# A change to a kernel

A Trainium2 kernel in Tile. Each change is traced through the code before it is run; then its result is given, and at the end why.

## The inputs

From the reference program:

~~~python
D_MODEL = 2048
BATCH = 1
SEQ = 512
DEPTH = 1
CHUNK = 64
PLE_DIM = 256
D_MIX = D_MODEL
RET_WIDTH = D_MIX // 2
DIFF_WIDTH = D_MIX - RET_WIDTH
RET_HEADS = 8
RET_DV = RET_WIDTH // RET_HEADS
RET_DK = RET_DV // 2
DIFF_HEADS = 8
DIFF_DV = DIFF_WIDTH // DIFF_HEADS
DIFF_DH = DIFF_DV // 2
Q_BLOCK = 128
ROPE_BASE = 10000.0
EPS = 1e-6
RET_Q_COLS = RET_HEADS * RET_DK
RET_K_COLS = RET_HEADS * RET_DK
RET_V_COLS = RET_WIDTH
RET_G_COLS = RET_WIDTH
DIFF_Q_COLS = DIFF_HEADS * 2 * DIFF_DH
DIFF_K_COLS = DIFF_HEADS * 2 * DIFF_DH
DIFF_V_COLS = DIFF_WIDTH
DIFF_G_COLS = DIFF_WIDTH
D_IN = RET_Q_COLS + RET_K_COLS + RET_V_COLS + RET_G_COLS + DIFF_Q_COLS + DIFF_K_COLS + DIFF_V_COLS + DIFF_G_COLS
kernel_name = 'hybrid_retention_diffattn_layer'
F32 = jnp.float32
_first_inputs = setup_inputs
_narrow_inputs = setup_inputs
~~~

The reference program's inputs, by name, type and shape:

~~~text
x: float32 [1, 512, 2048]
p: float32 [1, 1, 512, 256]
attn_norm: float32 [1, 2048]
w_in: float32 [1, 2048, 7168]
ret_gn: float32 [1, 1024]
diff_qn: float32 [1, 64]
diff_kn: float32 [1, 64]
diff_lq1: float32 [1, 64]
diff_lk1: float32 [1, 64]
diff_lq2: float32 [1, 64]
diff_lk2: float32 [1, 64]
diff_subln: float32 [1, 128]
w_out: float32 [1, 2048, 2048]
ple_norm: float32 [1, 2048]
w_ple_gate: float32 [1, 2048, 2048]
w_ple_proj: float32 [1, 256, 2048]
~~~

## The kernel

This version passes the check below.

~~~python
from collections import defaultdict
from contextlib import ExitStack
from functools import partial
import numpy as np
import concourse.bass as bass
import concourse.tile as tile
from concourse import mybir
from concourse.masks import make_identity
from concourse._compat import with_exitstack
F32 = mybir.dt.float32
F32R = mybir.dt.float32r
AF = mybir.ActivationFunctionType
ALU = mybir.AluOpType
AX = mybir.AxisListType
P = 128
S = 512
D = 2048
KB = D // P
EPS = 1e-6
CW = 256
OFF_RQ, OFF_RK, OFF_RV, OFF_RG = 0, 512, 1024, 2048
OFF_DQ, OFF_DK, OFF_DV, OFF_DG = 3072, 4096, 5120, 6144
NEG = -1.0e30
AHEAD = 600
WARM = 8
SCORES = ((6, 10, 14, 18), (8, 12, 16, 20))
TURNS = ((9, 13, 17, 21), (11, 15, 19, 23))
VALUES = (23, 25)
NORMS = (26, 28)
QK = (4, 6)
def f(ap):
    return ap.bitcast(F32)
@with_exitstack
def tile_layer(
    ctx: ExitStack,
    tc: tile.TileContext,
    xT: bass.AP,
    pT: bass.AP,
    w_in: bass.AP,
    w_out: bass.AP,
    w_gate: bass.AP,
    w_proj: bass.AP,
    cols: bass.AP,
    lams: bass.AP,
    cosT: bass.AP,
    sinT: bass.AP,
    decay: bass.AP,
    outT: bass.AP,
):
    nc = tc.nc
    PSUM = bass.MemoryType.PSUM
    const = ctx.enter_context(tc.tile_pool(name="const", bufs=1))
    upool = ctx.enter_context(tc.tile_pool(name="upool", bufs=1))
    wpool = ctx.enter_context(tc.tile_pool(name="wpool", bufs=4))
    onp = ctx.enter_context(tc.tile_pool(name="onp", bufs=1))
    tmp = ctx.enter_context(tc.tile_pool(name="tmp", bufs=2))
    small = ctx.enter_context(tc.tile_pool(name="small", bufs=4))
    ps = ctx.enter_context(tc.tile_pool(name="ps", bufs=1, space=PSUM))
    def bank(tag, bufs, name):
        return ps.tile([P, S], F32, tag=tag, name=name, bufs=bufs)
    nc.scalar.preload_act_table_set("natural_log_exp_and_others")
    ident = const.tile([P, P], F32, name="ident")
    make_identity(nc, ident)
    ones = const.tile([P, P], F32R, name="ones")
    nc.vector.memset(f(ones), 1.0)
    bd = const.tile([P, P], F32R, name="bd")
    nc.vector.memset(f(bd), 0.0)
    nc.vector.memset(f(bd)[0:64, 0:64], 1.0)
    nc.vector.memset(f(bd)[64:128, 64:128], 1.0)
    ct = const.tile([P, 43], F32, name="ct")
    nc.sync.dma_start(ct, cols)
    g_attn, g_ple, g_ret = ct[:, 0:16], ct[:, 16:32], ct[:, 32:40]
    g_dk = ct[:, 41:42]
    eps1 = const.tile([P, 1], F32, name="eps1")
    nc.vector.memset(eps1, EPS)
    g_dq = const.tile([P, 1], F32, name="g_dq")
    nc.vector.tensor_scalar(g_dq, ct[:, 40:41], 0.125, None, ALU.mult)
    g_sub = const.tile([P, 1], F32, name="g_sub")
    nc.vector.tensor_scalar(g_sub, ct[:, 42:43], 0.8, None, ALU.mult)
    def split(hi, lo, src, gain=None):
        if gain is None:
            nc.scalar.activation(hi, src, AF.Copy)
            nc.vector.tensor_tensor(lo, src, f(hi), ALU.subtract)
        else:
            nc.scalar.activation(hi, src, AF.Copy, scale=gain)
            nc.vector.scalar_tensor_tensor(lo, src, gain, f(hi), ALU.mult, ALU.subtract)
    def mm3(out, ah, al, bh, bl, start, stop):
        nc.tensor.matmul(out, lhsT=ah, rhs=bh, start=start, stop=False, skip_group_check=True)
        nc.tensor.matmul(out, lhsT=ah, rhs=bl, start=False, stop=False, skip_group_check=True)
        nc.tensor.matmul(out, lhsT=al, rhs=bh, start=False, stop=stop, skip_group_check=True)
    def wchunk(wd, n0, nk, name):
        wv = wd.rearrange("(kb p) n -> p kb n", p=P)
        for k0 in range(0, nk, 4):
            kn = min(4, nk - k0)
            with tc.high_priority(offset=AHEAD):
                raw = wpool.tile([P, 4, CW], F32, tag="wraw", name=f"wr_{name}_{k0}", bufs=2)
                nc.sync.dma_start(raw[:, :kn, :], wv[:, k0:k0 + kn, n0:n0 + CW])
            for s in range(0, kn, 2):
                with tc.high_priority(offset=AHEAD):
                    wh = wpool.tile([P, 2, CW], F32R, tag="whi", name=f"wh_{name}_{k0 + s}")
                    wl = wpool.tile([P, 2, CW], F32R, tag="wlo", name=f"wl_{name}_{k0 + s}")
                    split(wh, wl, raw[:, s:s + 2, :])
                yield k0 + s, wh, wl
    def fm_products(acc, k, nk, wh, wl, mh, ml):
        for j in range(2):
            c = slice(j * P, (j + 1) * P)
            mm3(acc[j], wh[:, c], wl[:, c], mh[k], ml[k], k == 0, k == nk - 1)
    u_hi, u_lo = [], []
    def v_products(acc, k, wh, wl):
        for t in range(4):
            c = slice(t * P, (t + 1) * P)
            o = acc[t // 2][:, (t % 2) * CW:(t % 2 + 1) * CW]
            mm3(o, u_hi[k][:, c], u_lo[k][:, c], wh, wl, k == 0 and t % 2 == 0, k == KB - 1)
    agenda = defaultdict(list)
    clock = [0]
    def after(n, *todo):
        agenda[clock[0] + n].extend(todo)
    def tick():
        clock[0] += 1
        for step in agenda.pop(clock[0], ()):
            step()
    def run(job):
        for _ in job:
            tick()
    def flush():
        while agenda:
            tick()
    def proj_fm(wd, n0, nk, mh, ml, name, done, tag=("acc", 4)):
        acc = [bank(*tag, f"acc_{name}_{j}") for j in range(2)]
        for k0, wh, wl in wchunk(wd, n0, nk, name):
            for s in range(2):
                fm_products(acc, k0 + s, nk, wh[:, s, :], wl[:, s, :], mh, ml)
            if k0 + 2 < nk:
                yield
        done(acc)
        yield
    def proj_v(n0, name, done, tag=("acc", 4)):
        acc = [bank(*tag, f"acc_{name}_{j}") for j in range(2)]
        for k0, wh, wl in wchunk(w_in, n0, KB, name):
            for s in range(2):
                v_products(acc, k0 + s, wh[:, s, :], wl[:, s, :])
            if k0 + 2 < KB:
                yield
        done(acc)
        yield
    rcol = const.tile([P, 4], F32, name="rcol")
    R1 = const.tile([P, S], F32, name="R1")
    def split_v(acc, pool, name):
        vh = pool.tile([P, 4, CW], F32R, tag="vh", name=f"vh_{name}")
        vl = pool.tile([P, 4, CW], F32R, tag="vl", name=f"vl_{name}")
        for t in range(4):
            o = acc[t // 2][:, (t % 2) * CW:(t % 2 + 1) * CW]
            split(vh[:, t, :], vl[:, t, :], o, rcol[:, t:t + 1])
        return vh, vl
    def rsqrt(y, z, ss, scale):
        nc.scalar.activation(y, ss, AF.Ln, scale=scale)
        nc.scalar.activation(y, y, AF.Exp, scale=-0.5)
        nc.scalar.activation(z, y, AF.Square)
        nc.vector.scalar_tensor_tensor(z, ss, -0.5 * scale, z, ALU.mult, ALU.mult)
    def row_norm(ssum):
        def rms_inv(out, src, a, y, z):
            nc.vector.tensor_scalar(a, src, 1.0 / D, EPS, ALU.mult, ALU.add)
            rsqrt(y, z, a, 1.0)
            nc.vector.scalar_tensor_tensor(out, z, 1.5, y, ALU.add, ALU.mult)
        sh = tmp.tile([P, S], F32R, tag="hi", name="s1h", bufs=1)
        sl = tmp.tile([P, S], F32R, tag="lo", name="s1l", bufs=1)
        split(sh, sl, ssum)
        pc = bank("tp", 1, "rc_ps")
        for t in range(4):
            c = slice(t * P, (t + 1) * P)
            nc.tensor.matmul(pc[:, 2 * t:2 * t + 2], lhsT=sh[:, c], rhs=ones[:, 0:2],
                             start=True, stop=False, skip_group_check=True)
            nc.tensor.matmul(pc[:, 2 * t:2 * t + 2], lhsT=sl[:, c], rhs=ones[:, 0:2],
                             start=False, stop=True, skip_group_check=True)
        pr = bank("o", 1, "r1_ps")
        nc.tensor.matmul(pr, lhsT=ones, rhs=sh, start=True, stop=False)
        nc.tensor.matmul(pr, lhsT=ones, rhs=sl, start=False, stop=True)
        rms_inv(rcol, pc[:, 0:8].rearrange("p (t two) -> p t two", two=2)[:, :, 0],
                *(small.tile([P, 4], F32, tag="sts", name=f"rc{i}") for i in range(3)))
        rms_inv(R1, pr, tmp.tile([P, S], F32, tag="t0", name="r1a"),
                tmp.tile([P, S], F32, tag="y", name="r1y", bufs=1),
                tmp.tile([P, S], F32, tag="sq", name="r1z"))
    def squares(src, eps, name, pool=tmp, bufs=1):
        sq = pool.tile([P, S], F32, tag="sq", name=f"sq_{name}", bufs=2)
        nc.scalar.activation(sq, src, AF.Square)
        sh = pool.tile([P, S], F32R, tag="hi", name=f"sqh_{name}", bufs=bufs)
        sl = pool.tile([P, S], F32R, tag="lo", name=f"sql_{name}", bufs=bufs)
        nc.scalar.activation(sh, sq, AF.Identity, bias=eps)
        nc.vector.scalar_tensor_tensor(sl, sq, eps, f(sh), ALU.add, ALU.subtract)
        return sq, sh, sl
    def normed(t, sq, sel, width, tag, name, cut=None):
        z, sh, sl = sq
        ss = bank(tag, 1, f"ss_{name}")
        nc.tensor.matmul(ss, lhsT=sel, rhs=sh, start=True, stop=False)
        nc.tensor.matmul(ss, lhsT=sel, rhs=sl, start=False, stop=True)
        y = tmp.tile([P, S], F32, tag="y", name=f"y_{name}", bufs=1)
        rsqrt(y, z, ss, 1.0 / width)
        if cut is not None:
            nc.vector.scalar_tensor_tensor(y, ss, cut, y, ALU.is_lt, ALU.mult)
        nc.vector.tensor_tensor(t, t, y, ALU.mult)
        nc.vector.scalar_tensor_tensor(t, z, 1.5, t, ALU.add, ALU.mult)
    with ExitStack() as st:
        xp = st.enter_context(tc.tile_pool(name="xp", bufs=1))
        ssum = xp.tile([P, S], F32, name="ssum")
        warm = bank("tp", 1, "warm")
        wide = xp.tile([P, S], F32R, name="wide")
        nc.vector.memset(f(wide), 1.0)
        for _ in range(WARM):
            nc.tensor.matmul(warm, lhsT=wide[:, :P], rhs=wide, start=True, stop=True)
        start = [[bank(*tag, f"acc_{name}0_{j}") for j in range(2)]
                 for tag, name in ((("acc", 4), "dv"), (("sc", 2), "dq"))]
        for k in range(KB):
            xt = xp.tile([P, S], F32, tag=f"xt{k}", name=f"xt{k}")
            nc.sync.dma_start(xt, xT[k * P:(k + 1) * P, :])
            if k % 2 == 0:
                raw, wh, wl = ([wpool.tile([P, 2, CW], dt, tag=tag, name=f"{tag}{i}_{k}", bufs=n)
                                for i in range(2)] for tag, dt, n in
                               (("wraw", F32, 2), ("whi", F32R, 4), ("wlo", F32R, 4)))
            for i, off in enumerate((OFF_DV, OFF_DQ)):
                nc.sync.dma_start(raw[i][:, k % 2, :], w_in[k * P:(k + 1) * P, off:off + CW])
            uh = upool.tile([P, S], F32R, tag=f"uh{k}", name=f"uh{k}")
            ul = upool.tile([P, S], F32R, tag=f"ul{k}", name=f"ul{k}")
            split(uh, ul, xt, g_attn[:, k:k + 1])
            u_hi.append(uh)
            u_lo.append(ul)
            for i in range(2):
                split(wh[i][:, k % 2, :], wl[i][:, k % 2, :], raw[i][:, k % 2, :])
            v_products(start[0], k, wh[0][:, k % 2, :], wl[0][:, k % 2, :])
            fm_products(start[1], k, KB, wh[1][:, k % 2, :], wl[1][:, k % 2, :], u_hi, u_lo)
            sq = ssum if k == 0 else tmp.tile([P, S], F32, tag="sq", name=f"xsq{k}")
            nc.scalar.activation(sq, xt, AF.Square)
            if k:
                nc.vector.tensor_tensor(ssum, ssum, sq, ALU.add)
        row_norm(ssum)
    lt = const.tile([P, 4, 64], F32, name="lt")
    nc.sync.dma_start(lt, lams)
    lsum = const.tile([P, 2], F32, name="lsum")
    lpr = const.tile([P, 2, 64], F32, name="lpr")
    nc.vector.tensor_tensor(lpr[:, 0, :], lt[:, 0, :], lt[:, 1, :], ALU.mult)
    nc.vector.tensor_tensor(lpr[:, 1, :], lt[:, 2, :], lt[:, 3, :], ALU.mult)
    nc.vector.tensor_reduce(lsum, lpr, AX.X, ALU.add)
    lexp = const.tile([P, 2], F32, name="lexp")
    nc.scalar.activation(lexp, lsum, AF.Exp)
    lam = const.tile([P, 1], F32, name="lam")
    nc.vector.tensor_tensor(lam, lexp[:, 0:1], lexp[:, 1:2], ALU.subtract)
    nc.vector.tensor_scalar(lam, lam, 0.2, None, ALU.add)
    coef = const.tile([P, 2], F32, name="coef")
    labs = const.tile([P, 1], F32, name="labs")
    nc.vector.scalar_tensor_tensor(labs, lam, -1.0, lam, ALU.mult, ALU.max)
    nc.vector.tensor_scalar(labs, labs, 1.0, None, ALU.max)
    nc.vector.reciprocal(coef[:, 0:1], labs)
    nc.vector.scalar_tensor_tensor(coef[:, 1:2], lam, -1.0, coef[:, 0:1], ALU.mult, ALU.mult)
    eps_d = const.tile([P, 1], F32, name="eps_d")
    nc.vector.tensor_scalar(eps_d, coef[:, 0:1], coef[:, 0:1], EPS, ALU.mult, ALU.mult)
    nc.vector.tensor_scalar(eps_d, eps_d, 2.0**-62, None, ALU.max)
    thr = const.tile([P, 1], F32, name="thr")
    nc.vector.tensor_scalar(thr, coef[:, 0:1], 0.5, 2.0**64, ALU.min, ALU.mult)
    nc.vector.tensor_scalar(thr, thr, thr, None, ALU.mult)
    on_d = [onp.tile([P, S], F32, tag=f"ond{h}", name=f"ond{h}") for h in range(8)]
    A0, A1 = slice(0, 64), slice(64, 128)
    with ExitStack() as st:
        dp = st.enter_context(tc.tile_pool(name="dp", bufs=2))
        def stack_q(t, h):
            qa = dp.tile([P, S], F32R, tag="qa", name=f"qa{h}")
            qb = dp.tile([P, S], F32R, tag="qb", name=f"qb{h}")
            nc.scalar.activation(qa[A0], t[A0], AF.Copy, scale=g_dq[A0])
            nc.scalar.activation(qb[A1], t[A1], AF.Copy, scale=g_dq[A1])
            nc.vector.scalar_tensor_tensor(qa[A1], t[A0], g_dq[A0], f(qa)[A0], ALU.mult, ALU.subtract)
            nc.vector.scalar_tensor_tensor(qb[A0], t[A1], g_dq[A1], f(qb)[A1], ALU.mult, ALU.subtract)
            return qa, qb
        def stack_k(t, h):
            k0 = dp.tile([P, S], F32R, tag="k0", name=f"k0{h}")
            k1 = dp.tile([P, S], F32R, tag="k1", name=f"k1{h}")
            kl = dp.tile([P, S], F32R, tag="kl", name=f"kl{h}")
            nc.scalar.activation(k0[A0], t[A0], AF.Copy, scale=g_dk[A0])
            nc.scalar.activation(k1[A1], t[A1], AF.Copy, scale=g_dk[A1])
            nc.vector.tensor_copy(k0[A1], f(k0)[A0])
            nc.vector.tensor_copy(k1[A0], f(k1)[A1])
            nc.vector.scalar_tensor_tensor(kl[A0], t[A0], g_dk[A0], f(k0)[A0], ALU.mult, ALU.subtract)
            nc.vector.scalar_tensor_tensor(kl[A1], t[A1], g_dk[A1], f(k1)[A1], ALU.mult, ALU.subtract)
            return k0, k1, kl
        def diff_steps(h, pair):
            own = {}
            j = h % 2
            def scores(b):
                qa, qb = pair["q", j]
                k0, k1, kl = pair["k", j]
                L = (b + 1) * P
                c = slice(b * P, (b + 1) * P)
                sts = small.tile([P, 4], F32, tag="sts", name=f"sts{h}_{b}")
                pt = [dp.tile([P, S], F32, tag=f"p{i}", name=f"p{i}_{h}_{b}") for i in range(2)]
                for i, (qs, ks, half) in enumerate(((qa, k0, A0), (qb, k1, A1))):
                    sc = bank("sc", 2, f"sc{h}_{b}_{i}")[:, :L]
                    nc.tensor.matmul(sc, lhsT=qs[:, c], rhs=ks[:, :L], start=True, stop=False)
                    nc.tensor.matmul(sc, lhsT=qs[half, c], rhs=kl[half, :L], start=False, stop=True)
                    nc.vector.memset(sc[A0, L - 64:L], NEG)
                    nc.vector.tensor_reduce(sts[:, i:i + 1], sc, AX.X, ALU.max, negate=True)
                    nc.scalar.activation(pt[i][:, :L], sc, AF.Exp, bias=sts[:, i:i + 1],
                                         accum_out=sts[:, 2 + i:3 + i])
                rs = small.tile([P, 2], F32, tag="rs", name=f"rs{h}_{b}")
                nc.vector.reciprocal(rs, sts[:, 2:4])
                nc.vector.tensor_tensor(rs, rs, coef, ALU.mult)
                nc.scalar.activation(pt[0][:, :L], pt[0][:, :L], AF.Copy, scale=rs[:, 0:1])
                nc.vector.scalar_tensor_tensor(pt[0][:, :L], pt[1][:, :L], rs[:, 1:2], pt[0][:, :L],
                                               ALU.mult, ALU.add)
                own[b] = pt[0]
            def turn(b):
                if b == 0:
                    own["ath"] = dp.tile([P, 13 * P], F32R, tag="ath", name=f"ath{h}")
                    own["atl"] = dp.tile([P, 13 * P], F32R, tag="atl", name=f"atl{h}")
                L = (b + 1) * P
                tr = bank("tp", 1, f"tr{h}_{b}")
                for kb in range(b + 1):
                    nc.tensor.transpose(tr[:, kb * P:(kb + 1) * P], own[b][:, kb * P:(kb + 1) * P], ident)
                trv = tr[:, :L].rearrange("p (k q) -> p k q", q=P)
                hv, lv = (own[n].rearrange("p (x q) -> p x q", q=P)[:, b:b + 3 * b + 1:3, :]
                          for n in ("ath", "atl"))
                split(hv, lv, trv)
            def values():
                vh, vl = pair["v"]
                o = bank("o", 1, f"od{h}")
                hc = slice(j * P, (j + 1) * P)
                for kb in range(4):
                    c = slice((kb * 3 + kb) * P, (kb * 3 + 4) * P)
                    mm3(o[:, kb * P:], vh[:, kb, hc], vl[:, kb, hc], own["ath"][:, c], own["atl"][:, c],
                        kb == 0, kb == 3)
                nc.scalar.activation(on_d[h], o, AF.Copy)
                own["sq"] = squares(on_d[h], eps_d, f"d{h}", dp, 2)
            def norm():
                normed(on_d[h], own["sq"], ones, P, ("tp", "o")[j], f"d{h}", cut=thr)
            return scores, turn, values, norm
        def pair_jobs(hp):
            pair = {}
            def v_done(acc):
                pair["v"] = split_v(acc, dp, f"dv{hp}")
            def qk_done(which, stack):
                def done(acc):
                    pre = []
                    for j in range(2):
                        t = tmp.tile([P, S], F32, tag="t0", name=f"t0_{which}{hp}_{j}")
                        nc.vector.tensor_tensor(t, acc[j], R1, ALU.mult)
                        pre.append(t)
                    sqs = [squares(pre[0], eps1, f"{which}{hp}_0")]
                    def step(j):
                        if j:
                            sqs.append(squares(pre[1], eps1, f"{which}{hp}_1"))
                        normed(pre[j], sqs[j], bd, 64, ("tp", "o")[j], f"{which}{hp}_{j}")
                        pair[which, j] = stack(pre[j], 2 * hp + j)
                    after(QK[0], lambda: step(0))
                    after(QK[1], lambda: step(1))
                    if which == "k":
                        queue_heads()
                return done
            def queue_heads():
                for j, (s, t, v, n) in enumerate((diff_steps(2 * hp + j, pair) for j in range(2))):
                    for b in range(4):
                        after(SCORES[j][b], partial(s, b))
                        after(TURNS[j][b], partial(t, b))
                    after(VALUES[j], v)
                    after(NORMS[j], n)
            return v_done, qk_done("q", stack_q), qk_done("k", stack_k)
        for hp in range(4):
            v_done, q_done, k_done = pair_jobs(hp)
            if hp == 0:
                v_done(start[0])
                q_done(start[1])
            else:
                run(proj_fm(w_in, OFF_DQ + hp * CW, KB, u_hi, u_lo, f"dq{hp}", q_done))
            run(proj_fm(w_in, OFF_DK + hp * CW, KB, u_hi, u_lo, f"dk{hp}", k_done))
            if hp:
                run(proj_v(OFF_DV + hp * CW, f"dv{hp}", v_done))
        ahead = []
        for off, name in ((OFF_RQ, "rq0"), (OFF_RK, "rk0")):
            run(proj_fm(w_in, off, KB, u_hi, u_lo, name, ahead.append))
        run(proj_v(OFF_RV, "rv0", ahead.append, ("sc", 2)))
        flush()
    onr_pool = ctx.enter_context(tc.tile_pool(name="onr", bufs=1))
    on_r = [onr_pool.tile([P, S], F32, tag=f"onr{h}", name=f"onr{h}") for h in range(8)]
    with ExitStack() as st:
        rp = st.enter_context(tc.tile_pool(name="rp", bufs=2))
        rc = st.enter_context(tc.tile_pool(name="rc", bufs=1))
        cr = rc.tile([P, S], F32, name="cr")
        sr = rc.tile([P, S], F32, name="sr")
        nc.sync.dma_start(cr, cosT)
        nc.sync.dma_start(sr, sinT)
        nc.vector.tensor_tensor(cr, cr, R1, ALU.mult)
        nc.vector.tensor_tensor(sr, sr, R1, ALU.mult)
        def rope(acc, name):
            zs = tmp.tile([P, S], F32, tag="sq", name=f"zs_{name}")
            t = tmp.tile([P, S], F32, tag="t0", name=f"rt_{name}")
            for a in range(4):
                b = a ^ 1
                nc.scalar.activation(zs[32 * a:32 * a + 32], acc[32 * b:32 * b + 32], AF.Copy)
            nc.vector.tensor_tensor(t, acc, cr, ALU.mult)
            nc.vector.tensor_tensor(zs, zs, sr, ALU.mult)
            nc.vector.tensor_tensor(t, t, zs, ALU.add)
            return t
        def ret_steps(h, qkv):
            own = {}
            (qd, ql, half), ks = qkv["q", h], qkv["k", h]
            vh, vl = qkv["v"]
            hc = slice((h % 2) * P, (h % 2 + 1) * P)
            def scores(k0):
                if k0 == 0:
                    own["dec"] = rp.tile([P, S], F32, tag="dec", name=f"dec{h}")
                    nc.sync.dma_start(own["dec"], decay[h])
                for kb in (k0, k0 + 1):
                    N = S - kb * P
                    c = slice(kb * P, (kb + 1) * P)
                    sc = bank("sc", 2, f"rs{h}_{kb}")
                    nc.tensor.matmul(sc[:, :N], lhsT=ks[:, c], rhs=qd[:, kb * P:], start=True, stop=False)
                    nc.tensor.matmul(sc[:, :N], lhsT=ks[half, c], rhs=ql[half, kb * P:], start=False, stop=True)
                    sf = rp.tile([P, S], F32, tag="sf", name=f"sf{h}_{kb}")
                    sh = rp.tile([P, S], F32R, tag="sh", name=f"sh{h}_{kb}")
                    sl = rp.tile([P, S], F32R, tag="sl", name=f"sl{h}_{kb}")
                    nc.vector.tensor_tensor(sf[:, :N], sc[:, :N], own["dec"][:, :N], ALU.mult)
                    split(sh[:, :N], sl[:, :N], sf[:, :N])
                    own[kb] = sh, sl
            def values(k0):
                if k0 == 0:
                    own["o"] = bank("o", 1, f"or{h}")
                o = own["o"]
                for kb in (k0, k0 + 1):
                    N = S - kb * P
                    sh, sl = own[kb]
                    mm3(o[:, kb * P:], vh[:, kb, hc], vl[:, kb, hc], sh[:, :N], sl[:, :N], kb == 0, kb == 3)
                if k0:
                    nc.scalar.activation(on_r[h], o, AF.Copy)
                    own["sq"] = squares(on_r[h], eps1, f"r{h}")
            def norm():
                normed(on_r[h], own["sq"], ones, P, "tp", f"r{h}")
            return scores, values, norm
        due = [0]
        def queue_ret(h, qkv):
            s, v, n = ret_steps(h, qkv)
            due[0] = max(due[0], clock[0] + 2)
            for t, step in enumerate((partial(s, 0), None, partial(v, 0), None, partial(v, 2), None, n)):
                if step:
                    agenda[due[0] + t].append(step)
            agenda[due[0] + 2].append(partial(s, 2))
            due[0] += 4
        for g in range(2):
            qkv = {}
            def q_done(acc, g=g, qkv=qkv):
                for j in range(2):
                    t = rope(acc[j], f"q{g}_{j}")
                    ql = rc.tile([P, S], F32R, tag=f"ql{j}", name=f"ql{g}_{j}")
                    for i, (half, oth) in enumerate(((A0, A1), (A1, A0))):
                        qd = rc.tile([P, S], F32R, tag=f"qd{j}{i}", name=f"qd{g}_{j}{i}")
                        nc.scalar.activation(qd[half], t[half], AF.Copy)
                        nc.vector.tensor_copy(qd[oth], f(qd)[half])
                        nc.vector.tensor_tensor(ql[half], t[half], f(qd)[half], ALU.subtract)
                        qkv["q", 4 * g + 2 * j + i] = qd, ql, half
            def k_done(acc, g=g, qkv=qkv):
                for j in range(2):
                    t = rope(acc[j], f"k{g}_{j}")
                    for i, (half, oth) in enumerate(((A0, A1), (A1, A0))):
                        ks = rc.tile([P, S], F32R, tag=f"ks{j}{i}", name=f"ks{g}_{j}{i}")
                        nc.scalar.activation(ks[half], t[half], AF.Copy)
                        nc.vector.tensor_tensor(ks[oth], t[half], f(ks)[half], ALU.subtract)
                        qkv["k", 4 * g + 2 * j + i] = ks
            if g == 0:
                q_done(ahead[0])
                k_done(ahead[1])
            else:
                run(proj_fm(w_in, OFF_RQ + g * CW, KB, u_hi, u_lo, f"rq{g}", q_done))
                run(proj_fm(w_in, OFF_RK + g * CW, KB, u_hi, u_lo, f"rk{g}", k_done))
            for hp in range(2 * g, 2 * g + 2):
                def v_done(acc, hp=hp, qkv=qkv):
                    mine = {**qkv, "v": split_v(acc, rp, f"rv{hp}")}
                    queue_ret(2 * hp, mine)
                    queue_ret(2 * hp + 1, mine)
                if hp == 0:
                    v_done(ahead[2])
                else:
                    run(proj_v(OFF_RV + hp * CW, f"rv{hp}", v_done))
        ahead = []
        for i in range(2):
            run(proj_fm(w_in, OFF_DG + i * CW, KB, u_hi, u_lo, f"g8_{i}", ahead.append))
        flush()
    mixp = ctx.enter_context(tc.tile_pool(name="mixp", bufs=1))
    m_hi, m_lo = [None] * KB, [None] * KB
    def gates(off, on, gain, base, ahead=()):
        def gate(n, ag):
            for j in range(2):
                h = 2 * n + j
                g = tmp.tile([P, S], F32, tag="t0", name=f"g{base}_{h}")
                nc.vector.tensor_tensor(g, ag[j], R1, ALU.mult)
                nc.scalar.activation(g, g, AF.Silu)
                nc.vector.scalar_tensor_tensor(g, on[h], gain(h), g, ALU.mult, ALU.mult)
                b = base + h
                m_hi[b] = mixp.tile([P, S], F32R, tag=f"mh{b}", name=f"mh{b}")
                m_lo[b] = mixp.tile([P, S], F32R, tag=f"ml{b}", name=f"ml{b}")
                split(m_hi[b], m_lo[b], g)
        for n in range(4):
            if n < len(ahead):
                gate(n, ahead[n])
            else:
                run(proj_fm(w_in, off + n * CW, KB, u_hi, u_lo, f"g{base}_{n}",
                            lambda acc, n=n: gate(n, acc)))
    gates(OFF_DG, on_d, lambda h: g_sub, 8, ahead)
    gates(OFF_RG, on_r, lambda h: g_ret[:, h:h + 1], 0)
    h_hi, h_lo, h_sb = [], [], []
    ssum = small.tile([P, S], F32, name="ssum2", bufs=1)
    def residual(n, ao):
        for j in range(2):
            b = 2 * n + j
            pool, tag = (onp, f"ond{b}") if b < 8 else (onr_pool, f"onr{b - 8}")
            ht = pool.tile([P, S], F32, tag=tag, name=f"h{b}")
            nc.scalar.dma_start(ht, xT[b * P:(b + 1) * P, :])
            nc.vector.tensor_tensor(ht, ao[j], ht, ALU.add)
            hh = upool.tile([P, S], F32R, tag=f"uh{b}", name=f"hh{b}")
            hl = upool.tile([P, S], F32R, tag=f"ul{b}", name=f"hl{b}")
            split(hh, hl, ht, g_ple[:, b:b + 1])
            sq = ssum if b == 0 else tmp.tile([P, S], F32, tag="sq", name=f"hsq{b}")
            nc.scalar.activation(sq, ht, AF.Square)
            if b:
                nc.vector.tensor_tensor(ssum, ssum, sq, ALU.add)
            h_hi.append(hh)
            h_lo.append(hl)
            h_sb.append(ht)
    for n in range(8):
        run(proj_fm(w_out, n * CW, KB, m_hi, m_lo, f"o{n}", lambda acc, n=n: residual(n, acc)))
    p_hi, p_lo = [], []
    for k in range(2):
        pt = tmp.tile([P, S], F32, tag="t0", name=f"pt{k}")
        nc.scalar.dma_start(pt, pT[k * P:(k + 1) * P, :])
        ph = mixp.tile([P, S], F32R, tag=f"mh{8 + k}", name=f"ph{k}")
        pl = mixp.tile([P, S], F32R, tag=f"ml{8 + k}", name=f"pl{k}")
        split(ph, pl, pt)
        p_hi.append(ph)
        p_lo.append(pl)
    sh = tmp.tile([P, S], F32R, tag="hi", name="s2h", bufs=1)
    sl = tmp.tile([P, S], F32R, tag="lo", name="s2l", bufs=1)
    split(sh, sl, ssum)
    pr = bank("tp", 1, "r2_ps")
    nc.tensor.matmul(pr, lhsT=ones, rhs=sh, start=True, stop=False)
    nc.tensor.matmul(pr, lhsT=ones, rhs=sl, start=False, stop=True)
    a2 = tmp.tile([P, S], F32, tag="t0", name="a2")
    nc.vector.tensor_scalar(a2, pr, 1.0 / D, EPS, ALU.mult, ALU.add)
    y2 = tmp.tile([P, S], F32, tag="y", name="y2", bufs=1)
    z2 = tmp.tile([P, S], F32, tag="sq", name="z2")
    nc.scalar.preload_act_table_set("natural_log_exp_and_others")
    rsqrt(y2, z2, a2, 1.0)
    nc.vector.scalar_tensor_tensor(R1, z2, 1.5, y2, ALU.add, ALU.mult)
    def ple(n, tags=(("sc", 2), ("sc", 2))):
        pp = [bank(*tags[j], f"pp{n}_{j}") for j in range(2)]
        for _, wh, wl in wchunk(w_proj, n * CW, 2, f"pp{n}"):
            for k in range(2):
                fm_products(pp, k, 2, wh[:, k, :], wl[:, k, :], p_hi, p_lo)
        return pp
    def output(b, ag, pp, c):
        n = c.stop - c.start
        g = tmp.tile([P, S], F32, tag="t0", name=f"fg{b}_{c.start}")[:, :n]
        nc.vector.tensor_tensor(g, ag, R1[:, c], ALU.mult)
        nc.scalar.activation(g, g, AF.Sigmoid)
        nc.vector.tensor_tensor(g, pp[:, c], g, ALU.mult)
        nc.vector.tensor_tensor(h_sb[b][:, c], h_sb[b][:, c], g, ALU.add)
        nc.sync.dma_start(outT[b * P:(b + 1) * P, c], h_sb[b][:, c])
    def outputs(n, ag):
        pp = ple(n)
        for j in range(2):
            output(2 * n + j, ag[j], pp[j], slice(0, S))
    for n in range(7):
        run(proj_fm(w_gate, n * CW, KB, h_hi, h_lo, f"pg{n}", partial(outputs, n)))
    pp = ple(7, (("tp", 1), ("o", 1)))
    wv = w_gate.rearrange("(kb p) n -> p kb n", p=P)
    with tc.high_priority(offset=AHEAD):
        last = []
        for k0 in range(0, KB, 4):
            raw = wpool.tile([P, 4, CW], F32, tag="wraw", name=f"wr_pg7_{k0}", bufs=2)
            nc.sync.dma_start(raw, wv[:, k0:k0 + 4, 7 * CW:8 * CW])
            for s in range(0, 4, 2):
                wh, wl = (mixp.tile([P, 2, CW], F32R, tag=f"{t}{(k0 + s) // 2}", name=f"{t}_pg7_{k0 + s}")
                          for t in ("mh", "ml"))
                split(wh, wl, raw[:, s:s + 2, :])
                last.extend((wh[:, i, :], wl[:, i, :]) for i in range(2))
    for b, c in ((14, slice(0, S)), (15, slice(0, S // 2)), (15, slice(S // 2, S))):
        n = c.stop - c.start
        w = slice((b - 14) * P, (b - 13) * P)
        ag = bank("acc", 4, f"acc_pg7_{b}_{c.start}")[:, :n]
        for k, (wh, wl) in enumerate(last):
            mm3(ag, wh[:, w], wl[:, w], h_hi[k][:, c], h_lo[k][:, c], k == 0, k == KB - 1)
        output(b, ag, pp[b - 14], c)
def _tables():
    pos = np.arange(S, dtype=np.float32)
    inv = np.float32(10000.0) ** (-np.arange(32, dtype=np.float32) / np.float32(32))
    ang = (pos[:, None] * inv[None, :].astype(np.float32)).astype(np.float32)
    cos, sin = np.cos(ang).T, np.sin(ang).T
    cosT = np.concatenate([cos, cos, cos, cos], 0).astype(np.float32)
    sinT = np.concatenate([-sin, sin, -sin, sin], 0).astype(np.float32)
    j = np.arange(P)[:, None]
    i = np.arange(S)[None, :]
    lg = np.log1p(-np.exp2(-5.0 - np.arange(8)))
    dec = np.exp(np.abs(i - j)[None] * lg[:, None, None]) * 64.0 ** -0.5
    dec = np.where((j // 64 <= i // 64)[None], dec, 0.0).astype(np.float32)
    return np.ascontiguousarray(cosT), np.ascontiguousarray(sinT), np.ascontiguousarray(dec)
def kernel(**inputs):
    import concourse.bacc as _bacc
    from concourse.bass_utils import run_bass_kernel_spmd as _run
    a = {n: np.asarray(v) for n, v in inputs.items()}
    def blocks(v):
        return v.reshape(-1, P).T
    def twice(v):
        return np.concatenate([v, v]).reshape(P, 1)
    cols = np.concatenate(
        [blocks(a["attn_norm"][0]), blocks(a["ple_norm"][0]), blocks(a["ret_gn"][0]),
         twice(a["diff_qn"][0]), twice(a["diff_kn"][0]), a["diff_subln"][0].reshape(P, 1)], 1)
    lams = np.stack([a["diff_lq1"][0], a["diff_lk1"][0], a["diff_lq2"][0], a["diff_lk2"][0]])
    lams = np.broadcast_to(lams[None], (P, 4, 64))
    cosT, sinT, dec = _tables()
    arrays = {
        "xT": a["x"][0].T, "pT": a["p"][0, 0].T, "w_in": a["w_in"][0], "w_out": a["w_out"][0],
        "w_gate": a["w_ple_gate"][0], "w_proj": a["w_ple_proj"][0],
        "cols": cols, "lams": lams, "cosT": cosT, "sinT": sinT, "decay": dec,
    }
    arrays = {n: np.ascontiguousarray(v) for n, v in arrays.items()}
    nc = _bacc.Bacc("TRN2", target_bir_lowering=False, num_devices=1)
    args = [
        nc.dram_tensor(n, v.shape, mybir.dt.from_np(v.dtype), kind="ExternalInput").ap()
        for n, v in arrays.items()
    ]
    args.append(nc.dram_tensor("outT", (D, S), F32, kind="ExternalOutput").ap())
    with tile.TileContext(nc) as tc:
        tile_layer(tc, *args)
    r = _run(nc, [arrays], core_ids=[0])
    return np.ascontiguousarray(r.results[0]["outT"].T).reshape(1, S, D)
~~~

## The check

Each version is built for the chip and then run in the instruction-level simulator with its race detector on. The run must end, and the outputs must be finite and agree with the reference within bounds. A version can fail by a data race, a semaphore race, a deadlock, NaN or inf, wrong values, a read of memory that it has not written, or a refusal by the build. The simulator fills memory that was never written with NaN and refuses most reads of bytes that still belong to an earlier tile. Tile gives a tile its slot at its first write; tiles of one tag take their slots in the order in which the code first writes them, while other ready work may be reordered; a deadlock over slots is found when the kernel is built.

## Change 1, to the kernel above

~~~diff
--- before.py
+++ after.py
@@ -23,10 +23,10 @@
 NEG = -1.0e30
 AHEAD = 600
 WARM = 8
-SCORES = ((6, 10, 14, 18), (8, 12, 16, 20))
-TURNS = ((9, 13, 17, 21), (11, 15, 19, 23))
-VALUES = (23, 25)
-NORMS = (26, 28)
+SCORES = ((7, 11, 15, 19), (9, 13, 17, 21))
+TURNS = ((10, 14, 18, 22), (12, 16, 20, 24))
+VALUES = (25, 29)
+NORMS = (28, 32)
 QK = (4, 6)
 def f(ap):
     return ap.bitcast(F32)
@@ -57,7 +57,7 @@
     small = ctx.enter_context(tc.tile_pool(name="small", bufs=4))
     ps = ctx.enter_context(tc.tile_pool(name="ps", bufs=1, space=PSUM))
     def bank(tag, bufs, name):
-        return ps.tile([P, S], F32, tag=tag, name=name, bufs=bufs)
+        return ps.tile([P, S], F32, tag=tag, name=name, bufs=1)
     nc.scalar.preload_act_table_set("natural_log_exp_and_others")
     ident = const.tile([P, P], F32, name="ident")
     make_identity(nc, ident)
@@ -180,11 +180,11 @@
         rms_inv(R1, pr, tmp.tile([P, S], F32, tag="t0", name="r1a"),
                 tmp.tile([P, S], F32, tag="y", name="r1y", bufs=1),
                 tmp.tile([P, S], F32, tag="sq", name="r1z"))
-    def squares(src, eps, name, pool=tmp, bufs=1):
+    def squares(src, eps, name, pool=tmp):
         sq = pool.tile([P, S], F32, tag="sq", name=f"sq_{name}", bufs=2)
         nc.scalar.activation(sq, src, AF.Square)
-        sh = pool.tile([P, S], F32R, tag="hi", name=f"sqh_{name}", bufs=bufs)
-        sl = pool.tile([P, S], F32R, tag="lo", name=f"sql_{name}", bufs=bufs)
+        sh = pool.tile([P, S], F32R, tag="hi", name=f"sqh_{name}", bufs=1)
+        sl = pool.tile([P, S], F32R, tag="lo", name=f"sql_{name}", bufs=1)
         nc.scalar.activation(sh, sq, AF.Identity, bias=eps)
         nc.vector.scalar_tensor_tensor(sl, sq, eps, f(sh), ALU.add, ALU.subtract)
         return sq, sh, sl
@@ -256,6 +256,12 @@
     thr = const.tile([P, 1], F32, name="thr")
     nc.vector.tensor_scalar(thr, coef[:, 0:1], 0.5, 2.0**64, ALU.min, ALU.mult)
     nc.vector.tensor_scalar(thr, thr, thr, None, ALU.mult)
+    def silus(acc, out):
+        for j in range(2):
+            nc.vector.tensor_tensor(out[j], acc[j], R1, ALU.mult)
+        for j in range(2):
+            ins = nc.scalar.activation(out[j], out[j], AF.Silu)
+        return ins
     on_d = [onp.tile([P, S], F32, tag=f"ond{h}", name=f"ond{h}") for h in range(8)]
     A0, A1 = slice(0, 64), slice(64, 128)
     with ExitStack() as st:
@@ -324,10 +330,12 @@
                     c = slice((kb * 3 + kb) * P, (kb * 3 + 4) * P)
                     mm3(o[:, kb * P:], vh[:, kb, hc], vl[:, kb, hc], own["ath"][:, c], own["atl"][:, c],
                         kb == 0, kb == 3)
-                nc.scalar.activation(on_d[h], o, AF.Copy)
-                own["sq"] = squares(on_d[h], eps_d, f"d{h}", dp, 2)
+                own["o"] = dp.tile([P, S], F32, tag="ot", name=f"ot{h}", bufs=1)
+                nc.scalar.activation(own["o"], o, AF.Copy)
+                own["sq"] = squares(own["o"], eps_d, f"d{h}", dp)
             def norm():
-                normed(on_d[h], own["sq"], ones, P, ("tp", "o")[j], f"d{h}", cut=thr)
+                normed(own["o"], own["sq"], ones, P, ("tp", "o")[j], f"d{h}", cut=thr)
+                nc.vector.scalar_tensor_tensor(on_d[h], own["o"], g_sub, on_d[h], ALU.mult, ALU.mult)
             return scores, turn, values, norm
         def pair_jobs(hp):
             pair = {}
@@ -369,6 +377,8 @@
             run(proj_fm(w_in, OFF_DK + hp * CW, KB, u_hi, u_lo, f"dk{hp}", k_done))
             if hp:
                 run(proj_v(OFF_DV + hp * CW, f"dv{hp}", v_done))
+            run(proj_fm(w_in, OFF_DG + hp * CW, KB, u_hi, u_lo, f"dg{hp}",
+                        lambda acc, hp=hp: silus(acc, [on_d[2 * hp + j] for j in range(2)])))
         ahead = []
         for off, name in ((OFF_RQ, "rq0"), (OFF_RK, "rk0")):
             run(proj_fm(w_in, off, KB, u_hi, u_lo, name, ahead.append))
@@ -476,30 +486,25 @@
                     run(proj_v(OFF_RV + hp * CW, f"rv{hp}", v_done))
         ahead = []
         for i in range(2):
-            run(proj_fm(w_in, OFF_DG + i * CW, KB, u_hi, u_lo, f"g8_{i}", ahead.append))
+            run(proj_fm(w_in, OFF_RG + i * CW, KB, u_hi, u_lo, f"rg{i}", ahead.append))
         flush()
     mixp = ctx.enter_context(tc.tile_pool(name="mixp", bufs=1))
-    m_hi, m_lo = [None] * KB, [None] * KB
-    def gates(off, on, gain, base, ahead=()):
-        def gate(n, ag):
-            for j in range(2):
-                h = 2 * n + j
-                g = tmp.tile([P, S], F32, tag="t0", name=f"g{base}_{h}")
-                nc.vector.tensor_tensor(g, ag[j], R1, ALU.mult)
-                nc.scalar.activation(g, g, AF.Silu)
-                nc.vector.scalar_tensor_tensor(g, on[h], gain(h), g, ALU.mult, ALU.mult)
-                b = base + h
-                m_hi[b] = mixp.tile([P, S], F32R, tag=f"mh{b}", name=f"mh{b}")
-                m_lo[b] = mixp.tile([P, S], F32R, tag=f"ml{b}", name=f"ml{b}")
-                split(m_hi[b], m_lo[b], g)
-        for n in range(4):
-            if n < len(ahead):
-                gate(n, ahead[n])
-            else:
-                run(proj_fm(w_in, off + n * CW, KB, u_hi, u_lo, f"g{base}_{n}",
-                            lambda acc, n=n: gate(n, acc)))
-    gates(OFF_DG, on_d, lambda h: g_sub, 8, ahead)
-    gates(OFF_RG, on_r, lambda h: g_ret[:, h:h + 1], 0)
+    m_hi, m_lo = ([mixp.tile([P, S], F32R, tag=f"{t}{b}", name=f"{t}{b}") for b in range(KB)]
+                  for t in ("mh", "ml"))
+    def gate(n, acc):
+        g = [tmp.tile([P, S], F32, tag="t0", name=f"rg_{n}_{j}") for j in range(2)]
+        silus(acc, g)
+        for j in range(2):
+            h = 2 * n + j
+            nc.vector.scalar_tensor_tensor(g[j], on_r[h], g_ret[:, h:h + 1], g[j], ALU.mult, ALU.mult)
+            split(m_hi[h], m_lo[h], g[j])
+    for n in range(4):
+        if n < 2:
+            gate(n, ahead[n])
+        else:
+            run(proj_fm(w_in, OFF_RG + n * CW, KB, u_hi, u_lo, f"rg{n}", partial(gate, n)))
+        for h in (2 * n, 2 * n + 1):
+            split(m_hi[8 + h], m_lo[8 + h], on_d[h])
     h_hi, h_lo, h_sb = [], [], []
     ssum = small.tile([P, S], F32, name="ssum2", bufs=1)
     def residual(n, ao):
~~~

### Trace

1. The hunks, in order.
- Constants: SCORES, TURNS, VALUES and NORMS move later. They set only the tick at which steps are traced.
- `bank`: `bufs=bufs` becomes `bufs=1`, so PSUM tags "acc", "sc", "tp" and "o" get one slot each, whatever the caller passes.
- `squares`: tags "hi" and "lo" are fixed at one slot, in `dp` too.
- `silus` is new: it multiplies two PSUM accumulators by R1 into `out`, then applies Silu.
- `values`/`norm`: a new tile "ot" (`dp`, one slot) holds o. `on_d[h]` is multiplied by it and by `g_sub`.
- The `dg{hp}` projection runs inside the differential loop and writes `on_d`.
- `ahead` holds the two RG projections. `m_hi`/`m_lo` are created up front, and `gate` is rewritten.

2. Timetable: is each name traced before its use?
- `k_done` runs at clock c. `proj_fm` makes eight yields, because k0 runs 0, 2, ..., 14.
- For hp=0, the `dg0` done callback runs before tick c+9, so `on_d[0]` and `on_d[1]` are written before norm at c+28 and c+32.
- For hp≥1, `dv` finishes before c+9 and `dg` before c+17. Values run at c+25 and c+29, so `pair["v"]` exists.
- Scores at c+7 and c+9 follow `after(QK[0], ...)` and `after(QK[1], ...)`, at c+4 and c+6.
- No missing name.

3. Stacks: can a later pair's q take a slot too early?
- Tag "qa" has two slots, one per head of the pair.
- For hp=0, the next `q_done` comes at about c+16, so its stacks are traced at c+20 and c+22. The old heads' last scores are at c+19 and c+21.
- Each old head's last read is therefore traced before the write that takes its slot.
- The k stacks come later still, at c+28 and c+30.

4. Tags "hi", "lo" and "ot" in `dp`: is one slot enough?
- Head j=0 writes them at 25 and reads them last at 28. Head j=1 writes at 29 and reads until 32.
- For hp≥1 the next `k_done` is 32 ticks on, so its values come far later. For hp=0 it is 24 ticks on, with values at c+49.
- The intervals do not overlap.

5. Operands.
- `scalar_tensor_tensor(on_d[h], own["o"], g_sub, on_d[h], ...)` has two SBUF inputs, both starting at partition 0, and a [P,1] scalar. The form is legal.
- `silus` reads one PSUM operand and R1 from SBUF, which respects the one-PSUM-input rule.
- `split(m_hi[8 + h], ...)` reads `on_d[h]`, written by `norm` before `flush()` ends.

6. SBUF space.
- `dp` loses one slot of "hi" and one of "lo", 2 KiB each, and gains "ot" at 2 KiB. The net change is minus 2 KiB per partition.
- `mixp` keeps the same 32 tags.
- Growth is negative, so no sum is needed.

7. PSUM slots: which banks exist now?
- Four tags at one slot each make four banks, where 4+2+1+1 = 8 were in use.
- The callers still make pairs: `start = [[bank(*tag, f"acc_{name}0_{j}") for j in range(2)] ...]`. This gives acc_dv0_0 and acc_dv0_1 on "acc", and acc_dq0_0 and acc_dq0_1 on "sc".
- Question: can the two tiles of a pair share a single slot?

8. First trip, k=0.
- `v_products(start[0], 0, ...)` has `o = acc[t // 2][...]`. For t=0 and t=1 it writes acc_dv0_0, which takes the only "acc" slot.
- For t=2 the first write goes to acc_dv0_1. It needs the slot back from acc_dv0_0.
- Release of acc_dv0_0 depends on all its accessors: the products for t=0 and t=1 at k=1..15, and then the reads in `split_v`, called from `v_done(start[0])`.
- So the first write of acc_dv0_1 must wait for matmuls traced after it.

9. Could reordering rescue this by running every product of acc_dv0_0 first, then those of acc_dv0_1?
- The products of one k share `wh[0]` and `wl[0]`. Tag "whi" has four slots, and each even k takes two (i=0,1).
- k=0 takes slots 0 and 1, and k=2 takes slots 2 and 3. At k=4 a new "whi" tile needs the slot of a k=0 tile.
- The k=0 tile for i=0 is read by t=2 and t=3 at k=0 and k=1, which write acc_dv0_1 and are blocked.
- acc_dv0_0 cannot get its k=4 product without the k=4 weights. Those weights wait for the blocked products, and the blocked products wait for the release of acc_dv0_0.
- The cycle closes under any order of other ready work.

10. Middle and last trips.
- At k=8 and k=15 nothing changes, since neither can be reached.
- The same cycle stands in the "sc" pair. `fm_products` writes `acc[j]` for j=0 then j=1 at every k, and both read `wh[1]`.
- The x-derived `u_hi` tiles have a tag per k, so they add no relief and no further cycle.

11. The remaining places, briefly.
- Every `proj_fm` and `proj_v` repeats the pair on one "acc" slot, with weights rotating through four "whi" slots over eight pairs of k.
- `ahead` wants two projections held at once on "acc": rq0 and rk0, later rg0 and rg1. That is four live tiles for one slot, and their readers are traced later.
- `ple(n)` takes two "sc" tiles, with `fm_products` interleaving them over k=0 and k=1.
- The single-tile users of "tp" and "o" already had one slot, so they are unaffected.

12. Weighing.
- The schedule constants, `silus`, `on_d` and the space check out.
- `bufs=1` in `bank` leaves two accumulators that are open together with one slot. With the "whi" rotation this is a circular wait on every schedule, met at the very first projection.
- It is not a race or a stale read, because slot allocation withholds the write rather than overlapping it. It is not a space refusal either, because demand on PSUM falls.
- The forecast is a deadlock over slots, found when the kernel is built.

Verdict before the run: it deadlocks (chance of passing: 2 in 100).

### Result

The version deadlocked.

~~~text
DeadlockException: Deadlock detected!
Tile acc_dv0_1_114 (needed by I-141, InstMatmult from kernel.py::88) is waiting for a slot of tag 'acc' of pool 'ps' (bufs=1); all of that tag's slots are held by acc_dv0_0_113.
Tile acc_dq0_1_116 (needed by I-150, InstMatmult from kernel.py::88) is waiting for a slot of tag 'sc' of pool 'ps' (bufs=1); all of that tag's slots are held by acc_dq0_0_115.
Tile wraw0_6_333 (needed by I-339, InstDMACopy from kernel.py::220) is waiting for a slot of tag 'wraw' of pool 'wpool' (bufs=2); all of that tag's slots are held by wraw0_4_261, wraw1_4_262.
Tile whi0_4_263 (needed by I-273, InstActivation from kernel.py::82) is waiting for a slot of tag 'whi' of pool 'wpool' (bufs=4); all of that tag's slots are held by whi0_0_121, whi0_2_191, whi1_0_122, whi1_2_192.
If the tiles on a line above must be live at the same time, raise bufs= for their tag or give some of them another tag.
  line 629, in kernel: with tile.TileContext(nc) as tc:
~~~

## Trying a fix

Step 8 found it: `acc_dv0_1_114` waits for `acc_dv0_0_113` on `acc` (bufs=1); step 10's `sc` pair is `acc_dq0_1_116` behind `acc_dq0_0_115`. Step 9's weight rotation is `whi0_4_263`, blocked by four held slots. `bank` must honour its callers' counts again.

~~~diff
--- before.py
+++ after.py
@@ -58,5 +58,5 @@
     ps = ctx.enter_context(tc.tile_pool(name="ps", bufs=1, space=PSUM))
     def bank(tag, bufs, name):
-        return ps.tile([P, S], F32, tag=tag, name=name, bufs=1)
+        return ps.tile([P, S], F32, tag=tag, name=name, bufs=bufs)
     nc.scalar.preload_act_table_set("natural_log_exp_and_others")
     ident = const.tile([P, P], F32, name="ident")
~~~

Four `acc` and two `sc` slots hold both open pairs; with `tp` and `o` they fill exactly 8 banks. The four `ahead` accumulators fit too. The new `dg` pair is read by `silus` at once. The single `hi`, `lo` and `ot` slots in `dp` stay: head 0 reads them last at 28 and head 1 writes at 29. What remains is a second fault hidden behind the build failure, which the counts make unlikely. Chance of passing: 93 in 100.

The patched version passed the check.

The run confirms that `bufs=bufs` cures the fault for the check; the patched version was not run on a chip. The cure gives up only the change's one slot per PSUM tag. `silus`, the `dg` projections inside the differential loop, the later timetable and the single `hi`, `lo` and `ot` slots in `dp` stay, but no run tested these hunks one by one.

## Why change 1 failed

The rule that decides is Tile's: a tile takes its slot at its first write, and the slot returns only after every access of the tile, those traced later included. Two accumulators of one tag can share a slot only if every access of the first can come before the first write of the second. Here they cannot: both are fed from the same weight tiles, and the four "whi" slots do not come free for k=4 until the second accumulator has used the k=0 and k=1 weights. Before the change `bank` passed on the caller's `bufs`, which kept both tiles of a pair live together.

On a chip. The build stops while the instructions are being ordered, so no program exists and nothing reaches a chip.

The trace in hindsight. The forecast was right, and by the real cause. Step 9 decided it: it tied the one-slot accumulators to the rotating weights and ruled out reordering as a rescue. The tick counts of steps 2 to 4 and the space of step 6 hold when recounted. One detail of step 11 is false: not every `proj_v` uses "acc", since `run(proj_v(OFF_RV, "rv0", ahead.append, ("sc", 2)))` puts its pair on "sc", which also had one slot here, so the conclusion stands. The failing build never reached the later pairs of step 11; the patched version restores their slots. Its pass also settles, for the check, the doubts about the timetable, the stacks, the single "hi", "lo" and "ot" slots and the operands.

To carry over. When a change lowers the slot count inside a shared tile helper, list every caller that keeps several of its tiles open at once. Then follow the rotating input tiles those accumulators share, to see whether any order of the work can free the slot.
